# A change to a kernel

A Trainium2 kernel in raw Bass. Each change is traced through the code before it is run; then its result is given, and at the end why.

## The inputs

From the reference program:

~~~python
D_MODEL = 1024
BATCH = 1
SEQ = 512
DEPTH = 2
DEC_BATCH = 1
DEC_SEQ = 32
PAST_LEN = 256
CHUNK = 64
HEAD_DIM = 64
H_A = 8
H_B = 4
H_C = 16
D_A = H_A * HEAD_DIM
D_B = H_B * 2 * HEAD_DIM
D_C = H_C * HEAD_DIM
IN_AB = 3 * D_A + 3 * D_B
IN_C = 3 * D_C + H_C
A_LEFT_CHUNKS = 8
A_PAST = A_LEFT_CHUNKS * CHUNK
A_BAND = A_PAST + CHUNK
REL_CLIP = 128
D_FF = 2816
N_SUB = 3
MACARON_W = 0.5
Q_BLOCK = 128
EPS = 1e-6
NEG_INF = -1e30
FORGET_BIAS_INIT = 3.0
ATTN_SCALE = HEAD_DIM ** -0.5
kernel_name = 'hybrid_chunk_stream_encoder_step'
_drawn_inputs = setup_inputs
def setup_inputs(seed: int = 0) -> dict:
    key = jax.random.key(seed)
    ks = jax.random.split(key, 32)
    n_even = (DEPTH + 1) // 2
    n_odd = DEPTH // 2
    a_win = min(A_PAST, PAST_LEN)
    def nrm(k, shape, s):
        return jax.random.normal(k, shape, jnp.float32) * s
    return {
        'x_prompt': nrm(ks[0], (BATCH, SEQ, D_MODEL), 1.0),
        'x_sample': nrm(ks[1], (DEC_BATCH, DEC_SEQ, D_MODEL), 1.0),
        'c_prompt': nrm(ks[2], (BATCH, D_MODEL), 1.0),
        'c_sample': nrm(ks[3], (DEC_BATCH, D_MODEL), 1.0),
        'cache_a_k': nrm(ks[4], (n_even, DEC_BATCH, a_win, H_A, HEAD_DIM), 1.0),
        'cache_a_v': nrm(ks[5], (n_even, DEC_BATCH, a_win, H_A, HEAD_DIM), 1.0),
        'cache_b_k': nrm(ks[6], (n_even, DEC_BATCH, PAST_LEN, H_B, 2 * HEAD_DIM), 1.0),
        'cache_b_v': nrm(ks[7], (n_even, DEC_BATCH, PAST_LEN, H_B, 2 * HEAD_DIM), 1.0),
        'cache_c_k': nrm(ks[8], (n_odd, DEC_BATCH, PAST_LEN, H_C, HEAD_DIM), 1.0),
        'cache_c_v': nrm(ks[9], (n_odd, DEC_BATCH, PAST_LEN, H_C, HEAD_DIM), 1.0),
        'cache_c_logf': jax.nn.log_sigmoid(FORGET_BIAS_INIT + nrm(ks[10], (n_odd, DEC_BATCH, PAST_LEN, H_C), 1.0)),
        'w_ada': nrm(ks[11], (DEPTH, D_MODEL, 3 * N_SUB * D_MODEL), 0.1 * D_MODEL ** -0.5),
        'b_ada': nrm(ks[12], (DEPTH, 3 * N_SUB * D_MODEL), 0.02),
        'norm_pre': 1.0 + nrm(ks[13], (DEPTH, N_SUB, D_MODEL), 0.05),
        'norm_post': 1.0 + nrm(ks[14], (DEPTH, N_SUB, D_MODEL), 0.05),
        'ffn_w_gate': nrm(ks[15], (DEPTH, 2, D_MODEL, D_FF), D_MODEL ** -0.5),
        'ffn_w_up': nrm(ks[16], (DEPTH, 2, D_MODEL, D_FF), D_MODEL ** -0.5),
        'ffn_w_down': nrm(ks[17], (DEPTH, 2, D_FF, D_MODEL), D_FF ** -0.5),
        'w_in_ab': nrm(ks[18], (n_even, D_MODEL, IN_AB), D_MODEL ** -0.5),
        'w_out_ab': nrm(ks[19], (n_even, D_A + D_B, D_MODEL), (D_A + D_B) ** -0.5),
        'relpos_a': nrm(ks[20], (n_even, H_A, 2 * REL_CLIP + 1), 0.2),
        'lambda_b': nrm(ks[21], (n_even, 4, HEAD_DIM), 0.1),
        'subln_b': 1.0 + nrm(ks[22], (n_even, 2 * HEAD_DIM), 0.05),
        'w_in_c': nrm(ks[23], (n_odd, D_MODEL, IN_C), D_MODEL ** -0.5),
        'b_f': FORGET_BIAS_INIT + nrm(ks[24], (n_odd, H_C), 0.5),
        'w_out_c': nrm(ks[25], (n_odd, D_C, D_MODEL), D_C ** -0.5),
    }
def setup_inputs(seed=0):
    import zlib
    import numpy as np
    out = dict(_drawn_inputs(seed))
    spreads = {}
    factors = {'relpos_a': 2.927}
    for name, (base, spread) in spreads.items():
        noise = np.random.default_rng([zlib.crc32(name.encode()), seed]).standard_normal(out[name].shape)
        drawn = base * np.exp(spread * noise) if base else spread * noise
        out[name] = __import__('jax').numpy.asarray(drawn.astype(out[name].dtype))
    for name, factor in factors.items():
        out[name] = (out[name] * factor).astype(out[name].dtype)
    return out
~~~

## The kernel

This version passes the check below. Parts that the changes do not touch are left out, as marked.

~~~python
from contextlib import ExitStack
import numpy as np
import concourse.bass as bass
from concourse import mybir
F32 = mybir.dt.float32
F32R = mybir.dt.float32r
I32 = mybir.dt.int32
ALU = mybir.AluOpType
ACT = mybir.ActivationFunctionType
AX = mybir.AxisListType
P = 128
DM = 1024
KT = DM // P
# ... lines 14 to 19 stand in the diff
HD = 64
REL = 128
NSUB = 6
# ... lines 23 to 25 left out
PSLOTS = 4
NRAW, NREG = 4, 3
KIND = ["ffn", "ab", "ffn", "ffn", "c", "ffn"]
JOB = 512
JOB_U = 4
JB = JOB // P
START = (0, 2, 1, 3)
# ... lines 33 to 35 left out
DCH = ((0, 8), (8, 7), (15, 7))
ONCE = {"ffn": 6, "ab": 2, "c": 2}
POOL_X = {"ffn": (4, 5, 6, 7), "ab": (6, 7), "c": (6, 7)}
# ... lines 39 to 41 left out
GU_JOBS = {0: {f: 4 + i for i, f in enumerate((4, 6, 8, 10, 12, 14, 16, 18))},
# ... lines 43 to 47 left out
JOB_ORDER = list(START) + list(range(4, NJOB))
JOB_POS = {n: i for i, n in enumerate(JOB_ORDER)}
# ... lines 50 to 71 left out
    def load(self, name, tiles, split=True, hl=None):
# ... lines 73 to 90 left out
    def step(self, name, halves):
        self.done += 1
        for a in halves:
            self.count[name, a] = self.done
# ... lines 95 to 102 left out
        both = [(("d", j, m, c), (0, 1)) for m in range(6) for c in range(3)] + [(("d", j, 6, 0), (0, 1))]
        late = [("d", j, 6, 1), ("d", j, 6, 2), ("d", j, 7, 0), ("d", j, 7, 1), ("d", j, 7, 2)]
    else:
        both = [(("o", j, m), (0, 1)) for m in range(2)]
        late = [("o", j, m) for m in range(2, KT)]
    return both, [(u, (0,)) for u in late], [(u, (1,)) for u in late]
# ... lines 109 to 117 left out
    for j, kind in enumerate(KIND):
# ... lines 119 to 158 left out
def program(nc, ins, outs):
# ... lines 160 to 164 left out
    U = ws.units
# ... lines 166 to 177 left out
    rel_scratch = nc.dram_tensor("rel_scratch", (8, P, 384), F32, kind="Internal").ap()
# ... lines 179 to 193 left out
    with ExitStack() as ctx:
        def sem(name):
            return ctx.enter_context(nc.semaphore(name))
        cursor = [((nc.sbuf_base + 63) // 64) * 64]
        def sb_at(name, shape, dt, offset):
            return nc.alloc_sbuf_tensor_at(name, shape, dt, offset=offset)
        def size(shape):
            return int(np.prod(shape[1:])) * 4
        def sb(name, shape, dt=F32):
            t = sb_at(name, shape, dt, cursor[0])
            cursor[0] += (size(shape) + 31) // 32 * 32
            return t
# ... lines 206 to 213 left out
        y = sb_at("y", [P, KT, TOK], F32, h_at)
        pre = sb_at("pre", [P, KT, TOK], F32, lo_at)
        work = sb("work", [P, 2, TOK])
# ... lines 217 to 226 stand in the diff
        causal = sb("causal", [P, P])
        eps = sb("eps", [P, 1])
# ... lines 229 to 231 left out
        norms = sb("norms", [P, 2, NSUB, KT])
        ada_b = sb("ada_b", [P, 2, 9 * KT])
# ... lines 234 to 240 stand in the diff
        row_inv = sb("row_inv", [P, 10])
# ... lines 242 to 252 left out
        def slots(kind, n, at, cols=P):
# ... lines 254 to 311 left out
        lin = ctx.enter_context(nc.psum_tensor("lin", [P, 4, 512], F32))
        ps_s = ctx.enter_context(nc.psum_tensor("ps_s", [P, 2, 512], F32))
        ps_t = ctx.enter_context(nc.psum_tensor("ps_t", [P, 512], F32))
        ps_o = ctx.enter_context(nc.psum_tensor("ps_o", [P, 512], F32))
# ... lines 316 to 319 left out
        def half(a):
            return slice(a * HALF, (a + 1) * HALF)
        def groups(a):
# ... lines 323 to 338 stand in the diff
        start_in = [sem(f"start_in{k}") for k in range(JOB_U * len(START))]
# ... lines 340 to 354 left out
        x_copied = sem("x_copied")
# ... lines 356 to 362 left out
        sq_done = sem("sq_done")
        sq_added = sem("sq_added")
        xy_done = sem("xy_done")
# ... lines 366 to 371 stand in the diff
        y_norm = sem("y_norm")
        x_done_p = sem("x_done_p")
        x_done_v = sem("x_done_v")
        pre_done = sem("pre_done")
# ... lines 376 to 380 left out
        job_coef = sem("job_coef")
# ... lines 382 to 465 left out
        def stages(emit, kind, after_first=None):
# ... lines 467 to 505 left out
        def rstd_at(j, a, n):
            return 2 + 4 * j + 2 * a + n if j + 1 < NSUB else 2 + 4 * j + a + n
# ... lines 508 to 616 left out
        def _(pool):
# ... lines 618 to 639 left out
            def cross(j, m, a):
                n = last_before(j, m, a)
                xs, ys, total = x[:, m, half(a)], y[:, m, half(a)], sums[:, a, 2, :]
                pool.wait_ge(y_done, n + 1)
                if m == 0:
                    nc.gpsimd.tensor_tensor(total, xs, ys, ALU.mult).then_inc(xy_added, 1)
                    return
                pool.wait_ge(xy_added, n - 1)
                nc.gpsimd.tensor_tensor(xy[:, half(n % 2)], xs, ys, ALU.mult).then_inc(xy_done, 1)
                xy_n[0] += 1
                pool.wait_ge(xy_done, xy_n[0])
                pool.wait_ge(xy_added, n)
# ... lines 652 to 661 stand in the diff
                    pool.wait_ge(y_norm, 2 * KT * j + KT * a + m + 1)
                    nc.gpsimd.tensor_tensor(x[:, m, half(a)], x[:, m, half(a)], y[:, m, half(a)], ALU.add)\
                        .then_inc(x_done_p, 1)
            def ffn_end(j):
                last = j + 1 == NSUB
# ... lines 667 to 680 left out
            def mixer_end(j, kind):
                for m in range(2):
                    cross(j, m, 0)
                    cross(j, m, 1)
# ... lines 685 to 699 stand in the diff
            def kv(st):
                if st.st < 8:
                    n = who(st.kind, st.st)
                    pool.wait_ge(pv_done, st.at("pv"))
# ... lines 704 to 741 left out
        def _(pe):
# ... lines 743 to 746 left out
            def chunk(name, halves, out, hi, lo, k0=0, first=True, last=True, gradual=None, mid=None):
# ... lines 748 to 750 left out
                w_h, w_l = slot_hi[u["hl"]], slot_lo[u["hl"]]
# ... lines 752 to 759 stand in the diff
                                                 start=first and k == 0 and n == 0,
                                                 stop=last and k == u["tiles"] - 1 and n == 2)
                m.then_inc(unit_done, 1)
# ... lines 763 to 770 stand in the diff
# ... lines 771 to 780 left out
            def first_cols(i):
                pe.wait_ge(rows_out, i + 1)
                out = job_cols(START[i])
                for b in range(JB):
# ... lines 785 to 810 stand in the diff
                pe.wait_ge(y_done, end)
            def head(j, kind):
                names = head_order(kind, j)
                prev = j - 1
                for a in (0, 1):
# ... lines 816 to 824 stand in the diff
                            base = ITEMS * ffn_index(j)
                            b = item_banks(item)[int(up)][0]
                            if item >= 2:
# ... lines 828 to 833 stand in the diff
                            k = name[3] if name[0] == "q" else None
                            b = 1 if k is None else (0, 2, 3)[k]
# ... lines 836 to 843 left out
            def gate_up(j):
                base = ITEMS * ffn_index(j)
                sums_at = {f + 2: n for f, n in GU_JOBS[j].items()}
                for i in range(2 * HEAD, ITEMS):
                    f = items_gu[i][0]
                    for up, name in enumerate((("g", j, f), ("u", j, f))):
# ... lines 850 to 856 stand in the diff
                groups_of = out_order(kind, j)
                for part, group in enumerate(groups_of):
                    for i, (name, halves) in enumerate(group):
                        m = name[2]
                        c = name[3] if kind == "ffn" else 0
                        for a in halves:
                            if c == 0:
                                if m >= 2:
                                    pe.wait_ge(sq_done, last_before(j, m - 2, a) + 1)
                                    pe.wait_ge(y_done, last_before(j, m - 2, a) + 1)
                                elif kind == "ffn":
                                    pe.wait_ge(prod_done if m else gate_read, base + ITEMS)
                        if kind == "ffn" and m == 0:
# ... lines 870 to 879 stand in the diff
            pe.wait_ge(const_in, 16 * 6)
            nc.tensor.transpose(ps_s[:, 0, 0:16], c_rows[:], ident[0:16, 0:16])
            nc.tensor.transpose(ps_s[:, 0, 16:112], norm_rows[:], ident[0:96, 0:96]).then_inc(const_tr, 1)
            nc.tensor.transpose(ps_s[:, 1, 0:72], ada_rows[:, 0, :], ident[0:72, 0:72])
            nc.tensor.transpose(ps_s[:, 1, 72:144], ada_rows[:, 1, :], ident[0:72, 0:72]).then_inc(const_tr, 1)
            pe.wait_ge(x_in, 32)
            for m in range(KT):
                if m >= 2:
                    pe.wait_ge(x_copied, m - 1)
                for t in range(QT):
                    nc.tensor.transpose(lin[:, 2 * (m % 2), t * P:(t + 1) * P], x_nat[:, t, m * P:(m + 1) * P], ident[:])
                nc.tensor.transpose(lin[:, 2 * (m % 2) + 1, 0:DEC], x_nat[0:DEC, QT, m * P:(m + 1) * P],
                                    ident[0:DEC, 0:DEC]).then_inc(xt_ps, 1)
# ... lines 893 to 895 left out
# ... lines 896 to 906 stand in the diff
            first_cols(3)
            def stage(st):
# ... lines 909 to 912 left out
                def lin_chunk(s, part_half):
                    k, part = divmod(s, 4)
# ... lines 915 to 925 left out
                    if kt == KT - 1:
                        m.then_inc(unit_done, 1)
                        steps[0] += 1
                        assert ws.count[u["name"], 0] == steps[0], u["name"]
# ... lines 930 to 936 stand in the diff
                    elif step == 9:
                        pe.wait_ge(kv_evac, evs + 2)
                        src = vT[:, :]
# ... lines 940 to 953 left out
                def scores(j):
                    t, hh = order[j]
                    par, r = st.par, rows(order[j][0])
                    hs = slice(HD * hh, HD * hh + HD)
                    q0 = t * P if t < QT else SEQ
# ... lines 959 to 964 stand in the diff
# ... lines 965 to 1055 left out
            for j, kind in enumerate(KIND):
# ... lines 1057 to 1059 left out
                else:
# ... lines 1061 to 1073 left out
                    if kind == "ab":
                        for hd in range(4):
# ... lines 1076 to 1082 left out
                            nc.tensor.transpose(ps_s[:, 1, 0:DEC], b_nat[0:DEC, hd, QT, :],
                                                ident[0:DEC, 0:DEC]).then_inc(ot_ps, 1)
                    pe.wait_ge(o_lo_done, off["c"]["ot"] if kind == "ab" else off["c"]["ot"] + 40)
# ... lines 1086 to 1091 stand in the diff
                    pe.wait_ge(x_done_p, by_pool)
# ... lines 1093 to 1102 left out
        def _(act):
            def split(name):
                u = U[name]
                act.wait_ge(raw_in[u["slot"]], u["landed"])
                if u["hl_prev"] is not None:
                    act.wait_ge(unit_done, ws.after(u["hl_prev"]))
                dst = slot_hi[u["hl"]]
                nc.scalar.activation(dst[:, 0:u["tiles"], :], raw[:, u["slot"], 0:u["tiles"], 0:dst.shape[-1]], ACT.Copy)\
                    .then_inc(hi_done, 1)
            def half_split(u, part):
# ... lines 1113 to 1117 left out
                nc.scalar.activation(slot_hi[u["hl"]][:, t, :], raw[:, u["slot"], t, :], ACT.Copy)\
                    .then_inc(hi_done if part else hi_half, 1)
            def take(j, m, a):
                n = last_before(j, m, a)
# ... lines 1122 to 1152 stand in the diff
                    act.wait_ge(job_coef, JOB_POS[6 * j + m // JB] + 1)
                    for g, c in groups(a):
                        k = nc.scalar.activation(h_hi[:, m, c], pre[:, m, c], ACT.Identity,
                                                 bias=co_shift[:, j % 2, m, g:g + 1], scale=1.0)
                    k.then_inc(h_hi_done, 1)
            def gate(j, i):
# ... lines 1159 to 1163 left out
                elif j > 0:
                    act.wait_ge(sq_added, out_total(j - 1))
# ... lines 1166 to 1174 left out
            def load_table(n, func):
                nc.scalar.activation(warm[:, n:n + 1], eps[:, 0:1], func)
            def tail_ffn(j):
                nxt = None if j + 1 == NSUB else head_order(KIND[j + 1], j + 1)
# ... lines 1179 to 1216 stand in the diff
                    hidden(0, 0, range(4, KT))
# ... lines 1218 to 1224 stand in the diff
                act.wait_ge(job_summed, len(START))
# ... lines 1226 to 1289 left out
            for m in range(KT):
                act.wait_ge(x_copied, m + 1)
                if m >= 3:
                    act.wait_ge(x_summed, m - 2)
                nc.scalar.activation(sums[:, :, 0, :] if m == 0 else two(work[:, m % 2, :]), two(x[:, m, :]),
                                     ACT.Square).then_inc(x_squared, 1)
            def rows_of(i):
                act.wait_ge(rows_ps, i + 1)
                nc.scalar.activation(start_rows(i), start_bank(i)[:, :], ACT.Copy).then_inc(rows_out, 1)
            act.wait_ge(lam_done, 2)
            nc.scalar.activation(lam[:, 2:4], lam[:, 0:2], ACT.Exp).then_inc(lam_done, 1)
            rows_of(0)
# ... lines 1302 to 1308 stand in the diff
            rows_of(3)
            def first_stage(st, evac, empty_turn):
                j = st.j
                if st.kind == "c":
# ... lines 1313 to 1319 stand in the diff
                for k in range(3):
# ... lines 1321 to 1438 left out
        def _(dve):
            def split(name):
                u = U[name]
                dve.wait_ge(hi_done, u["idx"] + 1)
                w_h, w_l = slot_hi[u["hl"]], slot_lo[u["hl"]]
                nc.vector.tensor_tensor(w_l[:, 0:u["tiles"], :], raw[:, u["slot"], 0:u["tiles"], 0:w_l.shape[-1]],
                                        w_h[:, 0:u["tiles"], :].bitcast(F32), ALU.subtract).then_inc(lo_done, 1)
# ... lines 1446 to 1458 left out
            def step(ins):
                ins.then_inc(coef, 1)
                coef_n[0] += 1
                dve.wait_ge(coef, coef_n[0])
# ... lines 1463 to 1484 left out
            def coefs(n):
# ... lines 1486 to 1488 left out
                def spread(a):
                    return a.rearrange("p (k o) -> p k o", o=1).broadcast_to([P, JB, 2])
                bias = spread(ada_b[:, j // 3, f0:f0 + JB])
                dve.wait_ge(job_summed, JOB_POS[n] + 1)
                src = job_cols(n).rearrange("p (k g) -> p k g", g=2)
                if kind == 0:
                    nc.vector.tensor_tensor(co_shift[:, par, tiles, :], src, bias, ALU.add).then_inc(job_coef, 1)
# ... lines 1496 to 1498 left out
                if kind == 1:
                    nc.vector.scalar_tensor_tensor(co_scale[:, par, tiles, :], co_tmp[:], 1.0, gain, ALU.add, ALU.mult)\
                        .then_inc(job_coef, 1)
                    return
# ... lines 1503 to 1547 stand in the diff
            def inputs(j, a, tiles):
                for m in tiles:
                    if m < KT:
                        xs = x[:, m, half(a)]
                        if j > 0:
                            by_pool, by_dve = x_adds(j - 1, a, m)
                            if m in POOL_X[KIND[j - 1]]:
                                dve.wait_ge(x_done_p, by_pool)
                            else:
                                dve.wait_ge(y_norm, 2 * KT * (j - 1) + KT * a + m + 1)
# ... lines 1558 to 1571 stand in the diff
                        p = m - 1
                        dve.wait_ge(h_hi_done, 2 * KT * j + KT * a + m)
                        for g, c in groups(a):
                            k = nc.vector.scalar_tensor_tensor(h_lo[:, p, c], pre[:, p, c], co_shift[:, j % 2, p, g:g + 1],
                                                               h_hi[:, p, c].bitcast(F32), ALU.add, ALU.subtract)
                        k.then_inc(h_lo_done, 1)
            def product(j, i):
# ... lines 1579 to 1582 left out
                nc.vector.tensor_tensor(hidden_work(i), hidden_work(i), gate_out(i, True), ALU.mult).then_inc(prod_done, 1)
# ... lines 1584 to 1591 left out
            def tail_ffn(j):
                nxt = None if j + 1 == NSUB else head_order(KIND[j + 1], j + 1)
# ... lines 1594 to 1596 left out
                if nxt is None:
# ... lines 1598 to 1601 left out
                    invert(rstd_at(j, 1, 1), 1, 0)
                    new_x(j, 1, range(KT))
# ... lines 1604 to 1619 stand in the diff
                        dve.wait_ge(y_norm, 2 * KT * j + KT * a + m + 1)
                        nc.vector.tensor_tensor(x[:, m, half(a)], x[:, m, half(a)], y[:, m, half(a)], ALU.add)\
                            .then_inc(x_done_v, 1)
            def tail_mixer(j):
# ... lines 1624 to 1651 stand in the diff
                product(j, 0)
# ... lines 1653 to 1718 left out
            for m in range(KT + 1):
                if m < KT:
                    dve.wait_ge(xt_ps, m + 1)
                    nc.vector.tensor_copy(x[:, m, 0:SEQ], lin[:, 2 * (m % 2), :])
                    nc.vector.tensor_copy(x[:, m, SEQ:TOK], lin[:, 2 * (m % 2) + 1, 0:DEC]).then_inc(x_copied, 1)
# ... lines 1724 to 1730 left out
            lam_p = xy[:, 0:2 * HD].rearrange("p (a d) -> p a d", a=2)
# ... lines 1732 to 1740 stand in the diff
            step(nc.vector.tensor_scalar(sub_g[:], sub_g[:], 1.0 - LAM_INIT, None, ALU.mult))
# ... lines 1742 to 1756 left out
            def first_stage(st):
                j = st.j
                if st.kind == "c":
# ... lines 1760 to 1766 stand in the diff
                    step(nc.vector.memset(rel_bias[0:HD, :, 2 * P - HD:2 * P], NEG))
                    step(nc.vector.tensor_copy(dist[:], dist_i[:]))
# ... lines 1769 to 1773 left out
            def stage(st):
                order, att = st.order, st.att
                lag = 3 if att == "b" else 2
                def add_bias(j):
                    t, hh = order[j]
                    r, n = rows(t), keys(t)
                    dst = probs[0:r, j % PSLOTS, :]
# ... lines 1781 to 1814 left out
                def invert(j):
                    r = rows(order[j][0])
                    dve.wait_ge(exp_done, st.at("s") + j + 1)
                    nc.vector.reciprocal(row_inv[0:r, j:j + 1], row_sum[0:r, j:j + 1]).then_inc(inv_done, 1)
# ... lines 1819 to 1828 left out
                def take(j, q):
                    t, hh = order[j]
                    r = rows(t)
                    dve.wait_ge(pv_done, st.at("pv") + q + 1)
                    if att == "b":
                        nc.vector.tensor_copy(b_nat[0:r, st.tile_of(-1), t, :], ps_o[0:r, (q % 2) * P:(q % 2) * P + P])\
                            .then_inc(o_read, 1)
                        return
                    nq = q // 2
                    if nq >= 2:
                        dve.wait_ge(ot_ps, st.at("ot") + nq - 1)
                    dve.wait_ge(inv_done, st.at("s") + j + 1)
                    nc.vector.tensor_scalar(o_nat[0:r, nq % 2, HD * hh:HD * hh + HD],
                                            ps_o[0:r, (q % 2) * P:(q % 2) * P + HD], row_inv[0:r, j:j + 1],
                                            None, ALU.mult).then_inc(o_read, 1)
# ... lines 1844 to 1871 left out
            def forget_gate():
# ... lines 1873 to 1878 left out
                def logits(a):
                    dve.wait_ge(fl_in, 32)
# ... lines 1881 to 1887 stand in the diff
                dve.wait_ge(fl_act, 1)
                fl(nc.vector.tensor_scalar(u_t[:], e_t[:], 1.0, None, ALU.add))
# ... lines 1890 to 1951 left out
def kernel(**inputs):
# ... lines 1953 to 1956 left out
    for name in _INS:
        a = np.ascontiguousarray(inputs[name])
        arrays[f"in_{name}"] = a
        ins.append(nc.dram_tensor(f"in_{name}", a.shape, mybir.dt.from_np(a.dtype), kind="ExternalInput").ap())
# ... lines 1961 to 1964 left out
~~~

## The check

Each version is built for the chip and then run in the instruction-level simulator with its race detector on. The run must end, and the outputs must be finite and agree with the reference within bounds. A version can fail by a data race, a semaphore race, a deadlock, NaN or inf, wrong values, a read of memory that it has not written, or a refusal by the build. The simulator fills memory that was never written with NaN and refuses most reads of bytes that still belong to an earlier tile.

## Change 1, to the kernel above

~~~diff
--- before.py
+++ after.py
@@ -14,6 +14,8 @@
 SEQ, DEC, PAST = 512, 32, 256
 TOK = SEQ + DEC
 HALF = TOK // 2
+NG = 4
+GT = HALF // NG
 QT = SEQ // P
 D_FF = 2816
 FT = D_FF // P
@@ -217,10 +219,13 @@
         sums_at = cursor[0]
         sums = sb("sums", [P, 2, 3, HALF])
         xy = sb("xy", [P, TOK])
-        mean_x = sb("mean_x", [P, TOK])
+        mean_c = sb("mean_c", [P, 2, GT])
         acc_at = cursor[0]
-        rstd = sb("rstd", [P, 2, 2, HALF])
-        acc = sb_at("acc", [P, 2, JOB], F32, acc_at)
+        acc = sb("acc", [P, 2, JOB])
+        rstd = sb_at("rstd", [P, 2, HALF], F32, acc_at)
+        root = sb_at("root", [P, 2, 2, GT], F32, acc_at + size([1, 2, HALF]))
+        q_c = sb_at("q_c", [P, 2, GT], F32, acc_at + size([1, 2, HALF]) + size([1, 2, 2, GT]))
+        assert size([1, 2, HALF]) + size([1, 6, GT]) <= size([1, 2, JOB])
         ident = sb("ident", [P, P])
         sel = sb("sel", [P, 2])
         mean_w = sb("mean_w", [P, P])
@@ -234,7 +239,6 @@
         co_scale = sb("co_scale", [P, 2, KT, 2])
         co_shift = sb("co_shift", [P, 2, KT, 2])
         co_gate = sb("co_gate", [P, 2, KT, 2])
-        co_gate2 = sb("co_gate2", [P, 2, KT, 2])
         co_tmp = sb("co_tmp", [P, JB, 2])
         neg_max = sb("neg_max", [P, 10])
         row_sum = sb("row_sum", [P, 10])
@@ -323,16 +327,19 @@
             return ((0, slice(0, HALF)),) if a == 0 else ((0, slice(HALF, SEQ)), (1, slice(SEQ, TOK)))
         def two(ap):
             return ap.rearrange("p (a n) -> p a n", a=2)
-        def stat_banks():
-            return ps_s[:, 0, 0:HALF], ps_s[:, 1, 0:HALF], ps_t[:, 0:HALF]
+        def stat(b):
+            return ps_s[:, 0, b * GT:(b + 1) * GT]
+        def root_bank(j, a, n):
+            return ps_s[:, 1, 0:HALF] if n == 1 or (j < 0 and a == 1) else ps_t[:, 0:HALF]
         def start_bank(i):
-            return (ps_o, ps_t)[i % 2]
+            return (ps_o, lin[:, 1, :], lin[:, 2, :], lin[:, 3, :])[i]
         def start_rows(i):
             return start_w[:, JOB_U * i, 0, :]
         def job_cols(n):
-            return (ps_o, ps_t)[JOB_POS[n] % 2][:, 0:2 * JB]
+            i = JOB_POS[n]
+            return (start_bank(i) if i < len(START) else (ps_o, ps_t)[i % 2])[:, 0:2 * JB]
         def square_slot(i):
-            return work[:, i // 2 % 2, half(i % 2)]
+            return two(work[:, i % 2, :])
         def coef_of(n):
             return n // 6, n % 6 // 2, slice(JB * (n % 2), JB * (n % 2) + JB)
         raw_in = [sem(f"raw_in{k}") for k in range(NRAW)]
@@ -366,6 +373,8 @@
         xy_added = sem("xy_added")
         mean_done = sem("mean_done")
         std_done = sem("std_done")
+        root_done = sem("root_done")
+        spread_done = sem("spread_done")
         rstd_done = sem("rstd_done")
         var_step = sem("var_step")
         var_done = sem("var_done")
@@ -652,10 +661,10 @@
                 nc.gpsimd.tensor_tensor(total, total, xy[:, half(n % 2)], ALU.add).then_inc(xy_added, 1)
             xy_n = [0]
             def norm_y(j, a, tiles):
-                pool.wait_ge(rstd_done, rstd_at(j, a, 1))
+                pool.wait_ge(rstd_done, 2 * j + a + 1)
                 for m in tiles:
                     pool.wait_ge(y_done, last_before(j, m, a) + 1)
-                    nc.gpsimd.tensor_tensor(y[:, m, half(a)], y[:, m, half(a)], rstd[:, a, 0, :], ALU.mult)\
+                    nc.gpsimd.tensor_tensor(y[:, m, half(a)], y[:, m, half(a)], rstd[:, a, :], ALU.mult)\
                         .then_inc(y_norm, 1)
             def add_x(j, a, tiles):
                 for m in tiles:
@@ -685,15 +694,15 @@
                 for m in range(2, KT):
                     cross(j, m, 0)
                 cross(j, 2, 1)
+                norm_y(j, 0, range(0, 2))
                 cross(j, 3, 1)
-                norm_y(j, 0, range(0, 3))
+                norm_y(j, 0, range(2, 5))
                 cross(j, 4, 1)
-                norm_y(j, 0, range(3, 6))
+                norm_y(j, 0, range(5, KT))
+                add_x(j, 0, POOL_X[kind][0:1])
                 cross(j, 5, 1)
-                norm_y(j, 0, range(6, KT))
-                add_x(j, 0, POOL_X[kind][0:1])
+                add_x(j, 0, POOL_X[kind][1:])
                 cross(j, 6, 1)
-                add_x(j, 0, POOL_X[kind][1:])
                 cross(j, 7, 1)
                 norm_y(j, 1, range(KT))
                 add_x(j, 1, POOL_X[kind])
@@ -752,8 +761,8 @@
                 for k in range(u["tiles"]):
                     if gradual is not None:
                         pe.wait_ge(h_lo_done, gradual + k + 1)
-                    if mid is not None and k == mid[0]:
-                        mid[1]()
+                    if mid is not None and k in mid:
+                        mid[k]()
                     for n, (w, mv) in enumerate(((w_h, hi), (w_h, lo), (w_l, hi))):
                         for a in halves:
                             m = nc.tensor.matmul(out[a], w[:, k, :], mv[:, k0 + k, half(a)],
@@ -763,8 +772,8 @@
                 steps[0] += 1
                 assert ws.count[name, halves[0]] == steps[0], (name, halves, steps[0])
             def first_rows(i):
-                if i >= 2:
-                    pe.wait_ge(job_coef, i - 1)
+                if i == 1:
+                    pe.wait_ge(x_copied, KT)
                 bank_i = start_bank(i)
                 for k in range(JOB_U):
                     pe.wait_ge(start_in[JOB_U * i + k], 16)
@@ -785,26 +794,42 @@
                     m = nc.tensor.matmul(out[:, 2 * b:2 * b + 2], start_rows(i)[:, b * P:(b + 1) * P], sel4[:],
                                          start=True, stop=True)
                 m.then_inc(job_summed, 1)
-            def sum_job(n):
+            def sum_job(n, j):
                 pe.wait_ge(acc_folded, JOB_POS[n] + 1 - len(START))
                 pe.wait_ge(job_coef, JOB_POS[n] - 1)
+                pe.wait_ge(pre_done, 2 * KT * (j + 1))
                 out = job_cols(n)
                 for b in range(JB):
                     m = nc.tensor.matmul(out[:, 2 * b:2 * b + 2], acc[:, 0, b * P:(b + 1) * P], sel[:],
                                          start=True, stop=True)
                 m.then_inc(job_summed, 1)
+            def group_sums(a, b):
+                for g in range(NG):
+                    m = nc.tensor.matmul(stat(b)[32 * g:32 * g + 32, :], mean_w[:, 0:32],
+                                         sums[:, a, b, g * GT:(g + 1) * GT], start=True, stop=True)
+                return m
             def mean(j, a):
                 end = last_before(j, KT - 1, a) + 1
-                kinds = 1 if j + 1 == NSUB else 3
                 pe.wait_ge(sq_added, end)
-                if kinds == 3:
+                if j + 1 < NSUB:
                     pe.wait_ge(xy_added, end)
                     pe.wait_ge(var_done, 2 + 2 * j + a)
                 else:
                     pe.wait_ge(std_done, rstd_at(j, a, 0))
-                for b in range(kinds):
-                    m = nc.tensor.matmul(stat_banks()[b], mean_w[:], sums[:, a, b, :], start=True, stop=True)
+                for b in range(3 if j + 1 < NSUB else 1):
+                    m = group_sums(a, b)
                 m.then_inc(mean_done, 1)
+            def spread(j, a, n):
+                pe.wait_ge(root_done, rstd_at(j, a, n) if j >= 0 else a + 1)
+                if n == 1:
+                    pe.wait_ge(rstd_done, 2 * j + a)
+                elif j >= 0:
+                    pe.wait_ge(pre_done, 2 * KT * (j + 1) + KT * a)
+                for g in range(NG):
+                    m = nc.tensor.matmul(root_bank(j, a, n)[:, g * GT:(g + 1) * GT],
+                                         ident[:, 32 * g:32 * g + 1].broadcast_to([P, P]), root[:, a, n - 1, :],
+                                         start=True, stop=True)
+                m.then_inc(spread_done, 1)
             def bank_free(j, b):
                 end = last_before(j, KT - 2 + b // 2, b % 2) + 1
                 pe.wait_ge(sq_done, end)
@@ -816,9 +841,8 @@
                     for i, name in enumerate(names):
                         mid = None
                         if a == 0 and j > 0:
-                            at = (0, 5) if KIND[prev] == "ffn" else (1, 2)
-                            if at[0] == i:
-                                mid = (at[1], lambda: mean(prev, 1))
+                            mid = {0: {4: lambda: mean(prev, 1)},
+                                   1: {1: lambda: spread(prev, 1, 1), 7: lambda: spread(prev, 1, 2)}}.get(i)
                         if kind == "ffn":
                             item = HEAD * a + i // 2
                             up = name[0] == "u"
@@ -828,6 +852,8 @@
                                 pe.wait_ge(prod_done if up else gate_read, base + item - 1)
                             elif j > 0:
                                 bank_free(prev, b)
+                            elif up:
+                                pe.wait_ge(job_coef, len(START))
                             out = {a: bank(b)}
                         else:
                             ev = Stage(kind, 0).ev() - 3
@@ -850,7 +876,7 @@
                         pe.wait_ge(prod_done if up else gate_read, base + i)
                         chunk(name, (0, 1), {a: lin[:, item_banks(i)[up][a], 0:HALF] for a in (0, 1)}, h_hi, h_lo)
                         if not up and f in sums_at:
-                            sum_job(sums_at[f])
+                            sum_job(sums_at[f], j)
             def project(j, kind):
                 base = ITEMS * ffn_index(j)
                 sums_behind = {f + 4: n for f, n in DN_JOBS[j].items()} if kind == "ffn" else {}
@@ -870,10 +896,16 @@
                             pe.wait_ge(act_lo_done, base + HEAD + sum(DCH[c]))
                         out = {a: bank(2 * (m % 2) + a) for a in halves}
                         src = (act_hi, act_lo) if kind == "ffn" else (o_hi, o_lo)
+                        mid = None
+                        if part == 2:
+                            mid = {1: {4: lambda: spread(j, 0, 1)}}
+                            if j + 1 < NSUB:
+                                mid[2] = {4 if kind == "ffn" else 2: lambda: spread(j, 0, 2)}
+                            mid = mid.get(i)
                         chunk(name, halves, out, *src, k0=DCH[c][0] if kind == "ffn" else 0, first=c == 0,
-                              last=kind != "ffn" or c == len(DCH) - 1)
+                              last=kind != "ffn" or c == len(DCH) - 1, mid=mid)
                         if part == 0 and i in sums_behind:
-                            sum_job(sums_behind[i])
+                            sum_job(sums_behind[i], j)
                         if part == 2 and i == 0:
                             mean(j, 0)
             pe.wait_ge(pool_const, 14)
@@ -896,11 +928,15 @@
             pe.wait_ge(vec_const, 2)
             pe.wait_ge(x_summed, KT - 1)
             for a in (0, 1):
-                nc.tensor.matmul(ps_s[:, a, 0:HALF], mean_w[:], sums[:, a, 0, :], start=True, stop=True)\
-                    .then_inc(mean_done, 1)
+                for g in range(NG):
+                    m = nc.tensor.matmul(stat(a)[32 * g:32 * g + 32, :], mean_w[:, 0:32],
+                                         sums[:, a, 0, g * GT:(g + 1) * GT], start=True, stop=True)
+                m.then_inc(mean_done, 1)
             pe.wait_ge(sel4_done, 1)
             first_cols(0)
             first_cols(1)
+            for a in (0, 1):
+                spread(-1, a, 2)
             first_rows(2)
             first_rows(3)
             first_cols(2)
@@ -930,7 +966,7 @@
                 def turn(step):
                     new, base = st.new, st.at("tr")
                     if st.st == 0 and step == 5:
-                        pe.wait_ge(var_done, 2 * st.j + 2)
+                        pe.wait_ge(pre_done, 2 * KT * (st.j + 1))
                     if step == 5:
                         pe.wait_ge(kv_evac, evs + 1)
                         src = kT[:, new, :]
@@ -959,6 +995,7 @@
                     if j == 0:
                         pe.wait_ge(kv_evac, evs)
                         pe.wait_ge(tr_out, st.at("tr"))
+                        pe.wait_ge(rstd_done, 2 * st.j)
                     if j >= 2:
                         pe.wait_ge(s_added, st.at("s") + j - 1)
                     lhs = qT[hs, par, q0:q0 + r]
@@ -1086,6 +1123,7 @@
                     pe.wait_ge(kv_evac, Stage(kind, 8).ev())
                 project(j, kind)
             mean(NSUB - 1, 1)
+            spread(NSUB - 1, 1, 1)
             for n, (a, t) in enumerate(nat_order):
                 for h in range(1 if t < 2 else 2):
                     by_pool, by_dve = x_adds(NSUB - 1, h, 4 * a + 3)
@@ -1122,31 +1160,39 @@
                 i = n - 2 * KT * j
                 act.wait_ge(unit_done, ws.count[item_unit(j, m), a])
                 src = bank(2 * (m % 2) + a)
+                gated = j + 1 < NSUB
                 if m == 0:
                     act.wait_ge(mean_done, 2 + 2 * j)
-                    dst = sums[:, a, 0, :]
+                    dst = sums[:, a, 0:2, :]
+                    act.wait_ge(job_coef, JOB_POS[6 * j + 5] + 1)
                 else:
-                    if i >= 4:
-                        act.wait_ge(sq_added, n - 3)
+                    if i >= 2:
+                        act.wait_ge(sq_added, n - 1)
                     dst = square_slot(i)
-                nc.scalar.activation(dst, src, ACT.Square).then_inc(sq_done, 1)
-                if m == 0:
-                    act.wait_ge(job_coef, JOB_POS[6 * j + 5] + 1)
-                for g, c in groups(a):
-                    k = nc.scalar.activation(y[:, m, c], src[:, c.start - a * HALF:c.stop - a * HALF], ACT.Identity,
+                k = nc.scalar.activation(dst[:, 0, :], src, ACT.Square)
+                cols = [(g, c, slice(c.start - a * HALF, c.stop - a * HALF)) for g, c in groups(a)]
+                if gated:
+                    for g, _, h in cols:
+                        k = nc.scalar.activation(dst[:, 1, h], src[:, h], ACT.Square, scale=co_gate[:, j % 2, m, g:g + 1])
+                k.then_inc(sq_done, 1)
+                for g, c, h in cols:
+                    k = nc.scalar.activation(y[:, m, c], src[:, h], ACT.Identity,
                                              scale=co_gate[:, j % 2, m, g:g + 1], bias=zero[:, 0:1])
                 k.then_inc(y_done, 1)
             def std_out(j, a):
                 act.wait_ge(mean_done, 2 + 2 * j + a + 1)
                 if a == 0 and KIND[j] == "ffn":
                     act.wait_ge(job_summed, len(jobs_by(j)))
-                nc.scalar.activation(rstd[:, a, 0, :], stat_banks()[0], ACT.Sqrt, bias=eps[:, 0:1]).then_inc(std_done, 1)
+                nc.scalar.activation(root[:, a, 0, :], stat(0), ACT.Sqrt, bias=eps[:, 0:1]).then_inc(std_done, 1)
             def jobs_by(j):
                 return list(START) + [n for q in range(j + 1) if q in GU_JOBS for n in
                                       list(GU_JOBS[q].values()) + list(DN_JOBS[q].values())]
             def std_x(j, a):
                 act.wait_ge(var_done, 2 + 2 * j + a + 1)
-                nc.scalar.activation(rstd[:, a, 1, :], mean_x[:, half(a)], ACT.Sqrt, bias=eps[:, 0:1]).then_inc(std_done, 1)
+                nc.scalar.activation(root[:, a, 1, :], mean_c[:, a, :], ACT.Sqrt, bias=eps[:, 0:1]).then_inc(std_done, 1)
+            def rstd_out(j, a):
+                act.wait_ge(spread_done, rstd_at(j, a, 1))
+                nc.scalar.activation(rstd[:, a, :], root_bank(j, a, 1), ACT.Copy).then_inc(rstd_done, 1)
             def hidden(j, a, tiles):
                 for m in tiles:
                     act.wait_ge(pre_done, 2 * KT * j + KT * a + m + 1)
@@ -1179,38 +1225,46 @@
                 take(j, 6, 0)
                 take(j, 7, 0)
                 std_out(j, 0)
+                rstd_out(j, 0)
                 take(j, 6, 1)
                 if nxt is None:
                     take(j, 7, 1)
                     std_out(j, 1)
+                    rstd_out(j, 1)
                     return
+                std_x(j, 0)
                 split(nxt[0])
-                std_x(j, 0)
+                hidden(j + 1, 0, range(0, 2))
                 split(nxt[1])
-                hidden(j + 1, 0, range(0, 3))
+                hidden(j + 1, 0, range(2, 4))
                 take(j, 7, 1)
-                hidden(j + 1, 0, range(3, KT))
+                hidden(j + 1, 0, range(4, KT))
                 split(nxt[2])
                 std_out(j, 1)
+                rstd_out(j, 1)
+                std_x(j, 1)
             def tail_mixer(j):
                 nxt = head_order(KIND[j + 1], j + 1)
                 for m in range(2, KT):
                     take(j, m, 0)
+                take(j, 2, 1)
                 std_out(j, 0)
-                take(j, 2, 1)
+                rstd_out(j, 0)
+                std_x(j, 0)
                 take(j, 3, 1)
-                std_x(j, 0)
+                hidden(j + 1, 0, range(0, 2))
                 take(j, 4, 1)
-                hidden(j + 1, 0, range(0, 2))
                 split(nxt[0])
+                hidden(j + 1, 0, range(2, 4))
                 take(j, 5, 1)
-                hidden(j + 1, 0, range(2, 4))
                 split(nxt[1])
+                hidden(j + 1, 0, range(4, KT))
                 take(j, 6, 1)
-                hidden(j + 1, 0, range(4, KT))
                 split(nxt[2])
                 take(j, 7, 1)
                 std_out(j, 1)
+                rstd_out(j, 1)
+                std_x(j, 1)
             def head_ffn(j):
                 if j == 0:
                     load_table(0, ACT.Silu)
@@ -1218,7 +1272,6 @@
                     split(("u", 0, 0))
                     split(("g", 0, 1))
                 else:
-                    std_x(j - 1, 1)
                     load_table(2 * j, ACT.Silu)
                 if j == 5:
                     act.wait_ge(lf_stored, 32)
@@ -1302,7 +1355,7 @@
             rows_of(1)
             for a in (0, 1):
                 act.wait_ge(var_done, a + 1)
-                nc.scalar.activation(rstd[:, a, 1, :], mean_x[:, half(a)], ACT.Sqrt, bias=eps[:, 0:1]).then_inc(std_done, 1)
+                nc.scalar.activation(root[:, a, 1, :], mean_c[:, a, :], ACT.Sqrt, bias=eps[:, 0:1]).then_inc(std_done, 1)
             hidden(0, 0, range(0, 4))
             split(("g", 0, 0))
             rows_of(2)
@@ -1313,7 +1366,6 @@
                     split(("q", j, 0, 2))
                 for k in range(3):
                     evac(k, 0)
-                std_x(j - 1, 1)
                 hidden(j, 1, range(KT))
                 if st.kind == "c":
                     forget_act()
@@ -1503,45 +1555,33 @@
                 g = co_gate[:, par, tiles, :]
                 step(nc.vector.scalar_tensor_tensor(g, co_tmp[:], 1.0, gain, ALU.add, ALU.mult))
                 if KIND[j] == "ffn":
-                    step(nc.vector.tensor_scalar(g, g, 0.5, None, ALU.mult))
-                nc.vector.tensor_tensor(co_gate2[:, par, tiles, :], g, g, ALU.mult).then_inc(job_coef, 1)
+                    nc.vector.tensor_scalar(g, g, 0.5, None, ALU.mult).then_inc(job_coef, 1)
+                else:
+                    dve.sem_inc(job_coef, 1)
             def add_squares(j, m, a):
                 n = last_before(j, m, a)
-                i = n - 2 * KT * j
-                plain, gated = sums[:, a, 0, :], sums[:, a, 1, :]
-                src = plain if m == 0 else square_slot(i)
                 dve.wait_ge(sq_done, n + 1)
-                dve.wait_ge(sq_added, n)
-                if j + 1 < NSUB:
-                    if m == 0:
-                        dve.wait_ge(job_coef, JOB_POS[6 * j + 5] + 1)
-                    for g, c in groups(a):
-                        c = slice(c.start - a * HALF, c.stop - a * HALF)
-                        gg = co_gate2[:, j % 2, m, g:g + 1]
-                        if m == 0:
-                            k = nc.vector.tensor_scalar(gated[:, c], src[:, c], gg, None, ALU.mult)
-                        else:
-                            k = nc.vector.scalar_tensor_tensor(gated[:, c], src[:, c], gg, gated[:, c], ALU.mult, ALU.add)
-                if m > 0:
-                    k = nc.vector.tensor_tensor(plain, plain, src, ALU.add)
-                elif j + 1 == NSUB:
+                if m == 0:
                     dve.sem_inc(sq_added, 1)
                     return
-                k.then_inc(sq_added, 1)
+                dve.wait_ge(sq_added, n)
+                kinds = slice(0, 2 if j + 1 < NSUB else 1)
+                total = sums[:, a, kinds, :]
+                nc.vector.tensor_tensor(total, total, square_slot(n - 2 * KT * j)[:, kinds, :], ALU.add)\
+                    .then_inc(sq_added, 1)
             def invert(count, a, n):
                 dve.wait_ge(std_done, count)
-                nc.vector.reciprocal(rstd[:, a, n, :], rstd[:, a, n, :]).then_inc(rstd_done, 1)
+                nc.vector.reciprocal(root[:, a, n, :], root[:, a, n, :]).then_inc(root_done, 1)
             var_n = [0]
             def var(ins):
                 ins.then_inc(var_step, 1)
                 var_n[0] += 1
                 dve.wait_ge(var_step, var_n[0])
             def new_mean(j, a):
-                _, gated, cross = stat_banks()
-                r, q, mx = rstd[:, a, 0, :], sums[:, a, 0, :], mean_x[:, half(a)]
-                dve.wait_ge(rstd_done, rstd_at(j, a, 1))
-                var(nc.vector.tensor_tensor(q, gated, r, ALU.mult))
-                var(nc.vector.scalar_tensor_tensor(q, cross, 2.0, q, ALU.mult, ALU.add))
+                r, q, mx = root[:, a, 0, :], q_c[:, a, :], mean_c[:, a, :]
+                dve.wait_ge(root_done, rstd_at(j, a, 1))
+                var(nc.vector.tensor_tensor(q, stat(1), r, ALU.mult))
+                var(nc.vector.scalar_tensor_tensor(q, stat(2), 2.0, q, ALU.mult, ALU.add))
                 var(nc.vector.tensor_tensor(q, q, r, ALU.mult))
                 var(nc.vector.tensor_tensor(q, q, mx, ALU.add))
                 nc.vector.tensor_scalar(mx, q, 0.0, None, ALU.max).then_inc(var_done, 1)
@@ -1558,14 +1598,15 @@
                                 nc.vector.tensor_tensor(xs, xs, y[:, m, half(a)], ALU.add).then_inc(x_done_v, 1)
                                 dve.wait_ge(x_done_v, by_dve)
                         if m == 0:
-                            dve.wait_ge(rstd_done, a + 1 if j == 0 else rstd_at(j - 1, a, 2))
+                            dve.wait_ge(spread_done, a + 1 if j == 0 else rstd_at(j - 1, a, 2))
                         if m % JB == 0:
                             dve.wait_ge(job_coef, JOB_POS[6 * j + 2 + m // JB] + 1)
                         if m == 0 and a == 0 and j > 0 and KIND[j - 1] == "ffn":
                             dve.wait_ge(unit_done, ws.after(("d", j - 1, 6, 2)))
                         for g, c in groups(a):
                             k = nc.vector.scalar_tensor_tensor(pre[:, m, c], x[:, m, c], co_scale[:, j % 2, m, g:g + 1],
-                                                               rstd[:, a, 1, c.start - a * HALF:c.stop - a * HALF],
+                                                               root_bank(j - 1, a, 2)[:, c.start - a * HALF:
+                                                                                      c.stop - a * HALF],
                                                                ALU.mult, ALU.mult)
                         k.then_inc(pre_done, 1)
                     if m > 0:
@@ -1604,16 +1645,18 @@
                     return
                 new_mean(j, 0)
                 add_squares(j, 6, 1)
-                split(nxt[0])
                 invert(rstd_at(j, 0, 2), 0, 1)
                 inputs(j + 1, 0, range(0, 2))
+                split(nxt[0])
+                inputs(j + 1, 0, range(2, 4))
                 split(nxt[1])
-                inputs(j + 1, 0, range(2, 4))
+                inputs(j + 1, 0, range(4, 6))
                 add_squares(j, 7, 1)
-                inputs(j + 1, 0, range(4, KT + 1))
+                inputs(j + 1, 0, range(6, KT + 1))
                 split(nxt[2])
                 invert(rstd_at(j, 1, 1), 1, 0)
                 new_mean(j, 1)
+                invert(rstd_at(j, 1, 2), 1, 1)
             def new_x(j, a, tiles):
                 for m in tiles:
                     if m not in POOL_X[KIND[j]]:
@@ -1624,28 +1667,26 @@
                 nxt = head_order(KIND[j + 1], j + 1)
                 for m in range(2, KT):
                     add_squares(j, m, 0)
+                add_squares(j, 2, 1)
                 invert(rstd_at(j, 0, 1), 0, 0)
                 new_mean(j, 0)
-                add_squares(j, 2, 1)
+                invert(rstd_at(j, 0, 2), 0, 1)
                 add_squares(j, 3, 1)
-                invert(rstd_at(j, 0, 2), 0, 1)
+                inputs(j + 1, 0, range(0, 2))
                 add_squares(j, 4, 1)
-                inputs(j + 1, 0, range(0, 2))
                 split(nxt[0])
+                inputs(j + 1, 0, range(2, 4))
                 add_squares(j, 5, 1)
-                inputs(j + 1, 0, range(2, 4))
                 split(nxt[1])
-                inputs(j + 1, 0, range(4, 6))
+                inputs(j + 1, 0, range(4, KT + 1))
                 add_squares(j, 6, 1)
-                inputs(j + 1, 0, range(6, KT + 1))
                 split(nxt[2])
                 add_squares(j, 7, 1)
                 invert(rstd_at(j, 1, 1), 1, 0)
                 new_mean(j, 1)
+                invert(rstd_at(j, 1, 2), 1, 1)
             def head_ffn(j):
                 split(("u", j, 1))
-                if j > 0:
-                    invert(rstd_at(j - 1, 1, 2), 1, 1)
                 inputs(j, 1, range(0, 2))
                 split(("g", j, 2))
                 inputs(j, 1, range(2, 4))
@@ -1732,9 +1773,9 @@
             nc.vector.tensor_tensor(lam_p, lam_in[:, 0:4:2, :], lam_in[:, 1:4:2, :], ALU.mult).then_inc(lam_done, 1)
             dve.wait_ge(lam_done, 1)
             nc.vector.tensor_reduce(lam[:, 0:2], lam_p, AX.X, ALU.add).then_inc(lam_done, 1)
+            dve.wait_ge(mean_done, 2)
             for a in (0, 1):
-                dve.wait_ge(mean_done, a + 1)
-                nc.vector.tensor_copy(mean_x[:, half(a)], ps_s[:, a, 0:HALF]).then_inc(var_done, 1)
+                nc.vector.tensor_copy(mean_c[:, a, :], stat(a)).then_inc(var_done, 1)
             dve.wait_ge(lam_done, 3)
             step(nc.vector.tensor_tensor(lam[:, 4:5], lam[:, 3:4], lam[:, 2:3], ALU.subtract))
             step(nc.vector.tensor_scalar(lam[:, 7:8], lam[:, 4:5], -LAM_INIT, None, ALU.add))
@@ -1760,7 +1801,6 @@
                     split(("q", j, 0, 2))
                     forget_gate()
                 else:
-                    invert(rstd_at(j - 1, 1, 2), 1, 1)
                     inputs(j, 1, range(KT + 1))
                     dve.wait_ge(rel_loaded, 16 * 8)
                     dve.wait_ge(pool_const, 15)
@@ -1881,7 +1921,6 @@
                     dve.wait_ge(unit_done, ws.count[("f", 4), a])
                     fl(nc.vector.tensor_scalar(z_t[:, half(a)], lin[0:16, 1, 0:HALF], bf_col[:, 0:1], None, ALU.add))
                 logits(0)
-                invert(rstd_at(3, 1, 2), 1, 1)
                 inputs(4, 1, range(KT + 1))
                 logits(1)
                 fl(nc.vector.scalar_tensor_tensor(e_t[:], z_t[:], -1.0, z_t[:], ALU.mult, ALU.min))
~~~

### Trace

1. Hunks in order.
- `NG=4`, `GT=68`.
- SBUF: `mean_c` replaces `mean_x`. `rstd` [P,2,272], `root` [P,2,2,68] and `q_c` [P,2,68] overlay `acc`. `co_gate2` is removed.
- Helpers: `stat(b)` in `ps_s` bank 0, `root_bank` in `ps_s` bank 1 or `ps_t`, start banks `ps_o` and lin 1 to 3, two wide square slots.
- Semaphores `root_done` and `spread_done`; `rstd_done` is renumbered.
- Pool: `norm_y` wait, `mixer_end` order.
- PE: `mid` dictionary, `first_rows` wait, `sum_job` wait, `group_sums`, `spread`, head and project placement, prologue, stage waits, final spread.
- ACT: `take` squares twice, `std_*`, `rstd_out`, tail orders.
- DVE: `coefs`, `add_squares`, `invert`, `new_mean`, `inputs`, tails, prologue copies, first stages.

2. Space. 2176 + 1088 + 544 = 3808 bytes, within `acc`'s 4096. The old `rstd` was 4352 bytes and also overlaid `acc`, so footprints shrink. Overlays that may start at `sums_at` are left out.

3. Statistics layout. Are the new matmuls legal and right? `mean_w[:, 0:32]` gives M=32 into `stat(b)[32*g:32*g+32]`, start partitions 0, 32, 64, 96, one column tile each. Group g holds tokens 68g to 68g+67. The columns b=0,1,2 end at 204 of 512. Each group is one `start=True` matmul; `first_mm` clears bits and not data, as the Trainium skill's PSUM page states, so earlier columns stay. `spread` uses column 32g of `ident` broadcast to 128, so out[m,t] = root[32g,t], written at columns 68g. All values are fp32, so layouts agree.

4. Counts. `root_done` starts with 2 increments, then sublayer j adds (0,1),(0,2),(1,1),(1,2): for j=0, 3,4,5,6, equal to `2+4j+2a+n`. For j=5: 23 and 24. Spreads are issued in the same order, and `inputs` waits 1, 2 at j=0, then 4 and 6 at j=1. `rstd_done` is 2j+a+1, matching `norm_y`.

5. Bank conflict on `ps_s` bank 0: could ACT read `stat(0)` while DVE reads `stat(1)`? Read against read also collides. `new_mean` waits `root_done`, whose `invert` waits `std_done`, after ACT's read. Rewriting by `mean(j,1)` waits `var_done` 3+2j, after DVE's reads. In the prologue DVE waits `mean_done` 2 before both copies, so PE is finished. For j=5, a=1, `std_done` ≥ 23 covers the sole reader. Closed.

6. `ps_s` bank 1. `spread(j,a,1)` waits `rstd_done` 2j+a, the previous `rstd_out`. The initial content for a=1 is read by `inputs(0,1)`; head's a=1 chunks need every `h_lo`, so PE is past those reads. `scores` j==0 now waits `rstd_done, 2 * st.j`. The final transposes' banks are left out.

7. `ps_t`. `spread(j,0,2)` waits `pre_done` 16(j+1), `spread(j,1,2)` 16(j+1)+8: the previous readers in `inputs`. `sum_job` waits `pre_done` 16(j+1), and `turn` step 5 the same value. Could that last wait hang? Head's a=1 chunk at k=7 already needs `h_lo` of tile 7, hence all 16. Closed.

8. Start banks. lin 1 to 3 are last used by the x transposes; `first_rows(1)` waits `x_copied, KT`, and rows 2 and 3 follow in PE order. `first_cols(i)` waits `rows_out`. In head j=0, the first up chunk waits `job_coef` 4, covering all four. The first gate chunk is unguarded and must use bank 0; `item_banks` is left out. Bank 0 is free after `x_copied`, since `start_bank` never returns it.

9. Prologue order. `spread(-1,0..1,2)` precedes `first_rows(2)` and needs `root_done` 2. ACT produces both roots after `rows_of(1)`, whose rows are already issued. The DVE inversions are in left-out lines; a hang would need the second to stand behind the job of `first_rows(2)` or `first_rows(3)`.

10. Squares. `take` m=0 writes `sums[:, a, 0:2, :]` after `mean_done` 2+2j, and waits for the gate coefficients before its scaled square; (g·y)² equals the old g²·y². Slots: i=2 and i=4 share `work[:,0]`; i=4 waits `sq_added, n - 1`, the count after `add_squares` of n-2. Exactly enough. The adder's two inputs are SBUF.

11. Semaphore question: `dve.sem_inc(sq_added, 1)` is a sequencer increment. Can it overtake the previous DVE increment? The previous one is tile 7, half 1 of j-1; DVE later waited `std_done`, which follows `mean_done`, which follows PE's wait on the full `sq_added`. The next add waits `sq_added, n`. Data came from ACT under `sq_done`. For `dve.sem_inc(job_coef, 1)`, `step` waited for the gate product. Both close.

12. Mixer tail by hand, square indices (2,0)=4 to (7,0)=9, (2,1)=10. PE: m=2,a=1, mean(j,0), then m=3 at k=4 spreads n=1. Needs: ACT `take(2,1)`, `std_out`; DVE `add_squares(2,1)`, `invert`. Neither needs m=3. At m=4, k=2 it spreads n=2: ACT `std_x` and DVE's second invert both precede work on m=3. PE chunk m=4 needs only `take(2,1)`. Pool `norm_y` 0:2 precedes `cross(3,1)`, matching `inputs` 0:2 after `add_squares(3,1)`. `take(5,1)` (index 13) needs 12, supplied by `add_squares(3,1)`; `take(6,1)` needs 13, supplied before `inputs` 2:4. `hidden(4:)` needs x tile 7 from Pool after `cross(5,1)`, and `take(5,1)` comes before. No cycle.

13. FFN tail. The late list is (6,1),(6,2),(7,0),(7,1),(7,2); k=4 exists in the 7- and 8-tile units. The spread in (7,0) needs `std_x`, behind `take(6,1)`, whose unit (6,2) is done. DVE `inputs(4:6)` precedes `add_squares(7,1)`; at m=5 it waits for `hidden(4)`, behind `take(7,1)`, which needs `sq_added` 14, already supplied by (7,0). No cycle.

14. Next head. `mean(prev,1)` at i=0, k=4 needs `take(7,1)` and its add, behind `split(nxt[2])`. Could that split wait for chunk 0? Head uses every name again for a=1, so `nxt[0]`'s slot stays held, and the split would hang if `nxt[2]` had the same slot; with `NREG` 3 they likely differ, but the assignment is left out. Spreads at i=1, k=1 and k=7 follow `std_out`, `rstd_out`, `std_x` and the inverts, all moved into the tails before the ACT head work. Closed.

15. Overlay lifetimes. `std_out` a=0 of an ffn waits for all its jobs summed before `root` is written. Rewriting `root` waits for the next `mean_done`, later in PE order than the old spreads; matmuls complete in order, as the Trainium skill's TensorE page says. Old `rstd` readers end at `y_norm`, which the next `h_lo` chain needs. The first `acc` writer's fence is left out; `pre_done` and `y_norm` would still cover every reader.

16. Operands. `inputs` reads one PSUM tensor beside SBUF `x`; `new_mean` reads one PSUM tensor each. `rstd_out` is a legal PSUM to SBUF copy.

17. Weighing. No printed line gives a fault. The riskiest new access is `spread` rewriting `ps_t` under `inputs`, closed by `pe.wait_ge(pre_done, 2 * KT * (j + 1) + KT * a)`. The remaining risk lies in left-out lines: the prologue inversions, final banks and overlays. The forecast is a pass.

Verdict before the run: it passes the check (chance of passing: 80 in 100).

### Result

The version passed the check. It also gave the right result on a Trainium2 chip.

## Why change 1 passed

A near version failed with a data race:

~~~text
PsumBankConflict: PSUM bank conflict (core 0): DVE READ(ps_s) and the earlier PE WRITE(ps_s) both use PSUM bank 4, partitions 0-31, and nothing orders them: the earlier instruction is PE instruction #65 and engine DVE is only synchronized with PE instructions through #64.
Prior Instruction I-2157 :  PE Matmult out=[dt.float32@ps_s_set+68:[[1024, 32], [1, 68]]] in=[dt.float32@sums_58_set+816:[[1632, 128], [1, 68]], dt.float32@mean_w_67_set:[[128, 128], [1, 32]]] start_tensor_calc=True stop_tensor_calc=True tile_size=(128, 32) tile_position=(0, 0) 
[cut]
~~~

From that version to this one:

~~~diff
--- before.py
+++ after.py
@@ -1774,6 +1774,6 @@
             dve.wait_ge(lam_done, 1)
             nc.vector.tensor_reduce(lam[:, 0:2], lam_p, AX.X, ALU.add).then_inc(lam_done, 1)
+            dve.wait_ge(mean_done, 2)
             for a in (0, 1):
-                dve.wait_ge(mean_done, a + 1)
                 nc.vector.tensor_copy(mean_c[:, a, :], stat(a)).then_inc(var_done, 1)
             dve.wait_ge(lam_done, 3)
~~~

The easiest break is the packing of three statistics into one bank. `stat(b)` returns `ps_s[:, 0, b * GT:(b + 1) * GT]`, so in the prologue the halves a=0 and a=1 are columns 0-67 and 68-135 of one bank. Before the change they were `ps_s[:, a, 0:HALF]`, two banks, and `dve.wait_ge(mean_done, a + 1)` was enough there.

Here `dve.wait_ge(mean_done, 2)` stands before both copies, so every prologue group sum has completed before DVE reads. The near version kept the wait of `a + 1`. Its message shows the PE write at `ps_s_set+68` with `mean_w` of 32 columns: the first group of `stat(1)`, on partitions 0-31. DVE was synchronized only through #64, so the reader is likely the copy of `stat(0)`. The columns are disjoint, but the bank and quadrant are the same. The rule comes from the message and from the Trainium skill's PSUM page: engines must be ordered by bank and quadrant, not by address.

In the later sublayers `mean` waits `var_done, 2 + 2 * j + a` (or `std_done` in the last) before rewriting the bank. `new_mean` starts only after `root_done`, which follows ACT's read of `stat(0)`.

The trace in hindsight. The forecast was right. Step 5 decided it: it tested bank 0 of `ps_s` and closed the prologue with the wait for `mean_done` 2 before both copies, the very line the near version lacks. Step 14 is too broad in two places, and its conclusion holds. The add of tile 7, half 1 stands behind `split(nxt[2])` only in the mixer tail; in `tail_ffn` both `take(j, 7, 1)` and `add_squares(j, 7, 1)` come before that split. The spread at k=1 follows only `std_out` and the first invert: `rstd_out` waits for that spread through `spread_done`, and `std_x` stands behind `rstd_out`. Steps 2, 6, 8, 9, 14 and 15 rest partly on left-out lines: overlays from `sums_at`, the final transposes' bank, `item_banks`, the prologue inversions, the weight-slot assignment and the fence of the first `acc` writer. The pass settles those doubts for this program; it does not print the lines.

To carry over. When results that had a PSUM bank each are packed into one bank, recheck every reader's wait: it must cover the last write by another engine to that bank and quadrant, not only the write of its own columns, unless that write itself waits for the read.
